# A change to a kernel

A Trainium2 kernel in raw Bass. Each change is traced through the code before it is run; then its result is given, and at the end why.

## The inputs

From the reference program:

~~~python
D_MODEL = 1024
BATCH = 1
SEQ = 256
DEPTH = 2
CHUNK = 64
Q_BLOCK = 128
PLE_DIM = 256
MLA_HEADS = 4
MLA_NOPE = 64
MLA_ROPE = 32
MLA_V = 64
MLA_Q_RANK = 192
MLA_KV_RANK = 128
ROPE_THETA = 10000.0
DIFF_HEADS = 4
DIFF_QK = 64
DIFF_V = 2 * DIFF_QK
SB_HEADS = 4
SB_D = 64
REL_BUCKETS = 32
REL_MAX_DIST = 128
N_EXPERTS = 16
N_GROUPS = 4
EXPERTS_PER_GROUP = N_EXPERTS // N_GROUPS
TOP_K = 2
D_EXPERT = 512
MLA_IN = MLA_Q_RANK + MLA_KV_RANK + MLA_ROPE
DIFF_IN = 2 * DIFF_HEADS * 2 * DIFF_QK + DIFF_HEADS * DIFF_V
SB_IN = 3 * SB_HEADS * SB_D
D_IN = MLA_IN + DIFF_IN + SB_IN
D_MIX = MLA_HEADS * MLA_V + DIFF_HEADS * DIFF_V + SB_HEADS * SB_D
DEEPNORM_ALPHA = (2 * DEPTH) ** 0.25
DEEPNORM_BETA = (8 * DEPTH) ** -0.25
EPS = 1e-5
NEG_INF = -1e30
GLA_HEADS = 4
GLA_DK = 128
GLA_DV = 128
GLA_QK = GLA_HEADS * GLA_DK
GLA_V = GLA_HEADS * GLA_DV
GLA_GATE_RANK = 16
GLA_GATE_NORM = 16.0
GLA_CHUNK = 64
GMLP_GROUPS = 4
GMLP_GROUP_CH = 128
GMLP_CHUNK = 128
MOBA_HEADS = 4
def setup_inputs(seed=0):
    out = dict(first_inputs(seed))
    for name, value in second_inputs(seed + 1).items():
        if name != "x":
            out[name + "_2"] = value
    return out
def setup_inputs(seed=0):
    import zlib
    import numpy as np
    out = dict(_drawn_inputs(seed))
    spreads = {}
    factors = {'mla_q_norm': 8.0,
     'mla_kv_norm': 4.767,
     'w_gate_up_2': 2.763,
     'b_gate_2': 7.772,
     'gla_norm_w_2': 27.333,
     'gmlp_ln_g_2': 51.629,
     'gmlp_ln_b_2': 48.596,
     'gmlp_b_s_2': 2.992}
    for name, (base, spread) in spreads.items():
        noise = np.random.default_rng([zlib.crc32(name.encode()), seed]).standard_normal(out[name].shape)
        drawn = base * np.exp(spread * noise) if base else spread * noise
        out[name] = __import__('jax').numpy.asarray(drawn.astype(out[name].dtype))
    for name, factor in factors.items():
        out[name] = (out[name] * factor).astype(out[name].dtype)
    return out
~~~

## The kernel

This version passes the check below. Parts that the changes do not touch are left out, as marked.

~~~python
from contextlib import ExitStack
import numpy as np
import concourse.mybir as mybir
F32 = mybir.dt.float32
F32R = mybir.dt.float32r
I32 = mybir.dt.int32
ALU = mybir.AluOpType
ACT = mybir.ActivationFunctionType
AX = mybir.AxisListType
P = 128
S = 256
NT = S // P
D = 1024
KD = D // P
DEPTH = 2
ALPHA = float((2 * DEPTH) ** 0.25)
EPS_LN = 1e-5
NEG = -1e30
N_EXP = 16
D_EXP = 512
Q_RANK, KV_RANK, ROPE = 192, 128, 32
MLA_W = Q_RANK + KV_RANK + ROPE
DIFF_W = 512
SB_W = 256
T5_STEPS = (12, 16, 23, 32, 46, 64, 91)
GQ, GK, GV, GG, GLR, GZ, MQ, MK, MV, GL = (int(v) for v in np.cumsum([0, 512, 512, 512, 512, 16, 1024, 512, 512, 512]))
ENGINES = (mybir.EngineType.SP, mybir.EngineType.PE, mybir.EngineType.DVE, mybir.EngineType.Activation,
           mybir.EngineType.Pool)
C_IDENT, C_TRI, C_ONES, C_SBKEEP, C_SBNEG, C_CAUSAL, C_CHUNK, C_SCAN, C_COL, C_RANK, C_SWAP, C_IOTA = (
    0, 128, 256, 384, 512, 640, 768, 832, 1088, 1096, 1112, 1144)
N_CONST = 1272
COL_INV1, COL_INV2, COL_SIGN, COL_NHALF, COL_PART = range(5)
SLOTS = P
def constants():
    c = np.zeros((P, N_CONST), np.float32)
    i = np.arange(P)
    c[:, C_IDENT:C_IDENT + P] = np.eye(P)
    c[:, C_TRI:C_TRI + P] = i[:, None] >= i[None, :]
    c[:, C_ONES:C_ONES + P] = 1.0
    c[:, C_SBKEEP:C_SBKEEP + P] = i[:, None] < i[None, :]
    c[:, C_SBNEG:C_SBNEG + P] = np.where(i[:, None] < i[None, :], 0.0, NEG)
    c[:, C_CAUSAL:C_CAUSAL + P] = np.where(i[None, :] <= i[:, None], 0.0, NEG)
    c[0:64, C_CHUNK:C_CHUNK + 64] = NEG
    scan = np.ones(256, np.float32)
    scan[::64] = 0.0
    c[:, C_SCAN:C_SCAN + 256] = scan
    f = np.arange(16, dtype=np.float32)
    inv1 = np.float32(10000.0) ** (-f / np.float32(16))
    inv2 = (1.0 / (np.float32(500000.0) ** (f * np.float32(2 / 32)))).astype(np.float32)
    c[:, C_COL + COL_INV1] = inv1[i % 16]
    c[:, C_COL + COL_INV2] = inv2[i % 16]
    c[:, C_COL + COL_SIGN] = np.where(i % 32 < 16, -1.0, 1.0)
# ... lines 53 to 60 stand in the diff
def bcast_last(ap, n):
    return ap.unsqueeze(2).to_broadcast([ap.shape[0], ap.shape[1], n])
def weight_plan(a):
    plan = []
    def add(name, w, r0, k, c0, n):
        plan.append((f"{name} {l}", w[r0:r0 + k * P, c0:c0 + n].rearrange("(k p) n -> p k n", p=P), k, n))
    def cols(name, w, c0, n=256):
        add(name, w, 0, KD, c0, n)
    def pair(name, w, c0):
        cols(name + "0", w, c0)
        cols(name + "1", w, c0 + 256)
    def halves(name, w, c0):
        add(name + "0", w, 0, 4, c0, 512)
        add(name + "1", w, 512, 4, c0, 512)
    def rows(name, w, r0):
        add(name, w, r0, 2, 0, D)
    for l in range(DEPTH):
        w = a["w_in"][l]
        c = MLA_W + 3 * DIFF_W
        cols("sb q", w, c)
        cols("sb k", w, c + 256)
        cols("sb v", w, c + 512)
        cols("mla 0", w, 0)
        cols("mla 1", w, 256, MLA_W - 256)
        c = MLA_W
        pair("diff q", w, c)
        pair("diff k", w, c + 512)
        halves("diff v", w, c + 1024)
        for i in (3, 0, 1, 2):
            rows(f"w_o {i}", a["w_o"][l], 256 * i)
        rows("ple proj", a["ple_proj"][l], 0)
        for half in range(2):
            halves(f"ple gate {half}", a["ple_gate"][l], 512 * half)
        add_experts(plan, a, l)
    for l in range(DEPTH):
        w = a["w_in_2"][l]
        pair("gla q", w, GQ)
        pair("gla k", w, GK)
        halves("gla v", w, GV)
        pair("gla g", w, GG)
        pair("gmlp u", w, GZ)
        halves("gmlp v", w, GZ + 512)
        pair("mix q", w, MQ)
        pair("mix k", w, MK)
        halves("mix v", w, MV)
        for i in range(3):
            for half in range(2):
                pair(f"branch gate {i}{half}", w, GL + i * D + 512 * half)
            for half in range(2):
                add(f"branch {i}{half}", a["w_branch_2"][l, i], 0, 4, 512 * half, 512)
        for i in range(4):
            rows(f"w_out {i}", a["w_out_2"][l], 256 * i)
        cols("ff1 0", a["w_ff1_2"][l], 0)
        for i in range(16):
            if i + 1 < 16:
                cols(f"ff1 {i + 1}", a["w_ff1_2"][l], 256 * (i + 1))
            rows(f"ff2 {i}", a["w_ff2_2"][l], 256 * i)
    return plan
def add_experts(plan, a, l):
    for e in range(N_EXP + 1):
        for i in range(2 if e < N_EXP else 0):
            for n in ("gate", "up"):
# ... lines 123 to 137 left out
    def mark(self, name, *label, by=1):
        self.count[name] = self.count.get(name, 0) + by
        if label:
            self.value[name, label] = self.count[name]
        return self.sem(name), by
# ... lines 143 to 150 left out
class Banks:
    def __init__(self, signals):
        self.signals, self.first = signals, {}
# ... lines 154 to 156 left out
    def hold(self, pe, label, banks, by):
        for sig, old in sorted({f for b in banks for f in self.former[b]}):
# ... lines 159 to 161 left out
        self.first[label] = banks[0]
# ... lines 163 to 169 left out
    def of(self, label):
        return self.first.get(label, 0)
# ... lines 172 to 179 left out
def build(nc, a, out):
    with ExitStack() as ctx:
        def sb(name, shape, dt=F32):
            return ctx.enter_context(nc.sbuf_tensor(name, shape, dt))
        sig = Signals(lambda name: ctx.enter_context(nc.semaphore(name)))
        banks = Banks(sig)
        UNIT = 2048
        NRAW, NSPLIT = 3, 3
        raw = sb("weights_raw", [P, NRAW, UNIT])
# ... lines 189 to 207 left out
        b1cols = sb("b1cols", [P, DEPTH, 4])
        b2cols = sb("b2cols", [P, DEPTH, 5])
        lam = sb("lam", [P, DEPTH, 4])
        rb_row = sb("rb_row", [P, 16])
        flags = sb("second_pass_flags", [P, DEPTH], I32)
# ... lines 213 to 215 left out
        before = const[:, C_SBKEEP:C_SBKEEP + P]
        chunk_mask = const[0:64, C_CHUNK:C_CHUNK + 64]
        swap32 = const[0:32, C_SWAP:C_SWAP + 32]
        col = lambda i: const[:, C_COL + i:C_COL + i + 1]
# ... lines 220 to 232 left out
        place = {name: u for u, (name, *_) in enumerate(plan)}
        assert len(place) == len(plan)
        class Unit:
            def __init__(self, u):
                self.u, (self.name, _, self.k, self.n) = u, plan[u]
                size = self.k * self.n
                self.raw, d = u % NRAW, u % NSPLIT
# ... lines 240 to 243 left out
        units = [Unit(u) for u in range(len(plan))]
        class Feed:
            def __init__(self, engine, part):
                self.engine, self.part, self.used, self.made = engine, part, 0, 0
            def __call__(self, *names):
                for name in names:
                    assert units[self.used].name == name, (units[self.used].name, name)
                    while self.made < min(self.used + NSPLIT, len(units)):
                        self.part(self.engine, units[self.made])
                        self.made += 1
                    self.used += 1
        def load_unit(sp, u):
            if u.u >= NRAW:
                sp.wait_ge(*sig.at("w_lo_dve", u.u - NRAW, 1))
                sp.wait_ge(*sig.at("w_lo_pool", u.u - NRAW))
            sp.dma_start(u.x.rearrange("p (k n) -> p k n", k=u.k), plan[u.u][1]).then_inc(
                *sig.landing(f"raw{u.raw}_loaded", u.u))
        def split_scalar(act, u):
            c1, _, c3 = u.cuts
            act.wait_ge(*sig.at(f"raw{u.raw}_loaded", u.u))
            if u.u >= NSPLIT:
                act.wait_ge(*sig.at("ps", units[u.u - NSPLIT].name))
            act.activation(u.flat[0][:, 0:c1], u.x[:, 0:c1], ACT.Copy).then_inc(*sig.mark("w_hi", u.u, 0))
            act.activation(u.flat[0][:, c1:c3], u.x[:, c1:c3], ACT.Copy).then_inc(*sig.mark("w_hi", u.u, 1))
        def split_vector(dve, u):
            for i, (c, e) in enumerate(((0, u.cuts[0]), (u.cuts[0], u.cuts[1]))):
# ... lines 270 to 277 left out
        def use(pe, name):
            u = units[place[name]]
# ... lines 280 to 339 left out
        def accumulate_rows(pe, names, x, k_of, label, first, final):
            if first:
                for t in range(NT):
                    banks.hold(pe, f"{label} t{t}", (4 + 2 * t, 5 + 2 * t), "dve_took")
            for i, name in enumerate(names):
                u = use(pe, name)
                for t in range(NT):
                    for half in range(2):
                        for k in range(u.k):
                            st = first and i == 0 and k == 0
# ... lines 350 to 391 left out
        def project_takes(e, feed, names, who, put):
            for i, name in enumerate(names):
# ... lines 394 to 481 left out
        def step(e, chain, ins, *label):
            ins.then_inc(*sig.mark(chain, *label))
            e.wait_ge(*sig.now(chain))
        pos_i = junk[:, 0:2 * S].bitcast(I32).rearrange("p (a s) -> p a s", a=2)
        lam_in = junk[:, 512:1024].rearrange("p (j l n) -> p j l n", l=DEPTH, j=4)
# ... lines 487 to 496 left out
        PI2 = float(np.float32(TWO_PI - PI1) - np.float32(np.float32(TWO_PI - PI1) % np.float32(2.0 ** -20)))
        PI3 = TWO_PI - PI1 - PI2
        MAGIC = 12582912.0
        def tables_sync(sp):
            sp.dma_start(const[:, :], a["consts"]).then_inc(*sig.landing("tables_in"))
            for i, name in enumerate(("positions", "positions_2")):
# ... lines 503 to 508 left out
            for j, n in enumerate(("q1", "k1", "q2", "k2")):
# ... lines 510 to 516 left out
            for l in range(DEPTH):
# ... lines 518 to 522 left out
        def tables_scalar(act):
# ... lines 524 to 528 left out
            for l in range(DEPTH):
# ... lines 530 to 532 left out
        def tables_vector(dve):
# ... lines 534 to 558 left out
            for l in range(DEPTH):
# ... lines 560 to 563 left out
            for l in range(DEPTH):
                dve.wait_ge(*sig.at("tab_act", f"lambda {l}"))
                step(dve, c, dve.tensor_tensor(lam[:, l, 2:3], lam[:, l, 0:1], lam[:, l, 1:2], ALU.subtract))
                lam_init = 0.8 - 0.6 * float(np.exp(-0.3 * l))
# ... lines 568 to 572 left out
            step(dve, c, dve.tensor_scalar(hit[:, 0, :], dist, 0.0, 16.0, ALU.is_gt, ALU.mult))
            step(dve, c, dve.scalar_tensor_tensor(dist, dist, -1.0, dist, ALU.mult, ALU.max))
            step(dve, c, dve.scalar_tensor_tensor(bucket, dist, 8.0, hit[:, 0, :].bitcast(F32), ALU.min, ALU.add))
            for s in T5_STEPS:
                step(dve, c, dve.scalar_tensor_tensor(bucket, dist, float(s), bucket.bitcast(F32), ALU.is_ge, ALU.add),
# ... lines 578 to 593 left out
        def tables_gpsimd(pool):
            for b in range(32):
                pool.wait_ge(*sig.at("tab_dve", f"bias {b - 2}" if b > 1 else "buckets"))
                pool.tensor_scalar(hit[:, b % 2, :], bucket.bitcast(F32), float(b), None, ALU.is_equal).then_inc(
# ... lines 598 to 635 left out
        def tensor_block1(pe, l):
# ... lines 637 to 661 left out
            project_T(pe, L("diff q0"), hT, taker)
# ... lines 663 to 725 left out
            for taken in (n_("diff q0"), n_("diff q1"), n_("diff v") + " t1"):
# ... lines 727 to 755 left out
        def scalar_block1(act, feed, tables, l):
# ... lines 757 to 783 left out
            project_takes(act, feed, L("diff q0"), "act_took", mine(into(dqT)))
# ... lines 785 to 815 left out
            for t in range(NT):
# ... lines 817 to 819 left out
                softmax_scalar(act, n_(f"mla s{t}"), t, float((64 + 32) ** -0.5), st_mla[t], M1[:, :, k0:k0 + n], "mla_dve")
# ... lines 821 to 846 left out
        def vector_block1(dve, feed, tables, l):
# ... lines 848 to 880 left out
            project_takes(dve, feed, L("diff q0"), "dve_took", mine(into(dqT)))
# ... lines 882 to 900 left out
            for q0 in (0, S):
                dve.tensor_tensor(sp_[:, :, q0:q0 + P], sp_[:, :, q0:q0 + P], keep, ALU.mult).then_inc(
# ... lines 903 to 907 left out
            for q0 in (0, S):
                dve.tensor_tensor(z[:, :, q0:q0 + P], z[:, :, q0:q0 + P], sneg, ALU.add).then_inc(
# ... lines 910 to 917 left out
            for t in range(NT):
                k0, n = seg(t)
                softmax_vector(dve, n_(f"mla s{t}"), t, float((64 + 32) ** -0.5), st_mla[t], chunk_fix(n), "mla_dve")
# ... lines 921 to 954 left out
            lam_init = 0.8 - 0.6 * float(np.exp(-0.3 * l))
# ... lines 956 to 967 left out
        def gpsimd_block1(pool, feed, tables, l):
# ... lines 969 to 981 left out
            feed(n_("diff q0"))
# ... lines 983 to 1005 left out
        sc, sel, slot, pick1, pick2, gate = (mem(8448 + 32 * i, 32).rearrange("p (t e) -> p t e", t=NT) for i in range(6))
# ... lines 1007 to 1009 left out
        most = small[:, 136:137]
# ... lines 1011 to 1018 left out
        def tensor_experts(pe, l):
# ... lines 1020 to 1050 left out
            b = banks.take(pe, n_("slot T"), "dve_took", among=4)
            for t in range(NT):
                last = transpose(pe, PS[0:16, b, t * P:(t + 1) * P], slot[:, t, :])
            last.then_inc(*sig.mark("ps", n_("slot T")))
            pe.wait_ge(*sig.at("dve_took", n_("slot T")))
# ... lines 1056 to 1078 left out
            def up(e_, i):
# ... lines 1080 to 1082 left out
                for j, which in enumerate(("gate", "up")):
# ... lines 1084 to 1095 left out
            def down(e_, half):
# ... lines 1097 to 1101 left out
                for k in range(4):
                    last = rows_still(pe, PS[:, b, :], u, at_k(hid_e, k, 0, SLOTS), at_k(u.pair, k, 0, 512), k == 0, k == 3,
# ... lines 1104 to 1138 left out
            pe.wait_ge(*sig.at("route_dve", n_("flag")))
        def scalar_experts(act, feed, l):
# ... lines 1141 to 1186 left out
                if e_ < N_EXP:
                    up(e_, 0)
                if e_ > 0:
                    turn_hidden(e_ - 1)
                if e_ < N_EXP:
                    up(e_, 1)
                    if e_ % 2 and e_ + 1 < N_EXP:
                        pick(e_ // 2 + 1)
                if e_ > 0:
                    down(e_ - 1, 0)
                    down(e_ - 1, 1)
            act.wait_ge(*sig.at("route_dve", n_("flag")))
        def route_vector(dve, l):
            n_ = lambda name: f"{name} {l}"
            c = "route_dve"
            s4 = sel.rearrange("p t (g i) -> p (t g) i", i=4)
            p6 = pairs.rearrange("p t (g i) -> p (t g) i", i=6)
            g8 = gs.rearrange("p t g -> p (t g)")
            i8 = ig.rearrange("p t g -> p (t g)")
            c2 = col1.rearrange("p t e -> p (t e)")
            def first_max(vals, n, found):
                step(dve, c, dve.tensor_reduce(c2, vals, AX.X, ALU.max))
                step(dve, c, dve.tensor_tensor(found, vals, col1.to_broadcast([P, NT, n]), ALU.is_equal))
                yield
                step(dve, c, dve.tensor_tensor(found, found, bcast_mid(const[:, C_RANK + 16 - n:C_RANK + 16], NT), ALU.mult))
                step(dve, c, dve.tensor_reduce(c2, found, AX.X, ALU.max))
                yield
                step(dve, c, dve.tensor_tensor(found, found, col1.to_broadcast([P, NT, n]), ALU.is_equal))
                yield
            dve.wait_ge(*sig.at("act_took", n_("router")))
            step(dve, c, dve.tensor_tensor(sel, sc, bcast_mid(rb_row[:, :], NT), ALU.add))
            yield
            for d0, w_, o_ in ((1, 3, 0), (2, 2, 3), (3, 1, 5)):
                step(dve, c, dve.tensor_tensor(p6[:, :, o_:o_ + w_], s4[:, :, 0:w_], s4[:, :, d0:d0 + w_], ALU.add))
                yield
            step(dve, c, dve.tensor_reduce(g8, p6, AX.X, ALU.max))
            yield
            yield from first_max(gs, 4, ig)
            step(dve, c, dve.tensor_tensor(s4, s4, bcast_last(i8, 4), ALU.mult))
            step(dve, c, dve.tensor_scalar(i8, i8, 1.0, -NEG, ALU.subtract, ALU.mult))
            step(dve, c, dve.tensor_tensor(s4, s4, bcast_last(i8, 4), ALU.add))
            yield
            yield from first_max(sel, 16, pick1)
            step(dve, c, dve.tensor_scalar(slot, pick1, NEG, None, ALU.mult))
            step(dve, c, dve.tensor_tensor(sel, sel, slot, ALU.add))
            yield
            yield from first_max(sel, 16, pick2)
            step(dve, c, dve.tensor_tensor(pick1, pick1, pick2, ALU.add))
            step(dve, c, dve.tensor_tensor(gate, pick1, sc, ALU.mult))
            yield
            step(dve, c, dve.tensor_reduce(c2, gate, AX.X, ALU.add))
            step(dve, c, dve.reciprocal(col1, col1))
            dve.tensor_tensor(gate, gate, col1.to_broadcast([P, NT, 16]), ALU.mult).then_inc(*sig.mark(c, n_("gate")))
            yield
        def counts_vector(dve, l):
            n_ = lambda name: f"{name} {l}"
            c = "route_dve"
            dve.wait_ge(*sig.at("ps", n_("counts")))
            b = banks.of(n_("counts"))
            dve.scalar_tensor_tensor(slot, pick1, -1000.0, PS[:, b, 0:32].rearrange("p (t e) -> p t e", t=NT), ALU.mult,
                                     ALU.add).then_inc(*sig.mark(c))
            dve.tensor_reduce(most, PS[:, b, 32:48], AX.X, ALU.max).then_inc(*sig.mark("dve_took", n_("counts")))
# ... lines 1249 to 1255 stand in the diff
            for t in range(NT):
                dve.wait_ge(*sig.at("moe_act", n_(f"h hi {t}")))
                lo_part(dve, h_split[1][:, t, :], h[:, t, :], h_split[0][:, t, :]).then_inc(*sig.mark("moe_dve", n_("h split")))
            dve.wait_ge(*sig.at("ple_act", n_("p hi")))
            lo_part(dve, opb[1][:, 0:2, :], pT, opb[0][:, 0:2, :]).then_inc(*sig.mark("ple_dve", n_("p")))
            feed(n_("ple proj"))
            take_steps(route, 5)
            for half in range(2):
                for t in range(NT):
                    name = n_(f"ple proj {half}{t}")
                    dve.wait_ge(*sig.at("ps", name))
                    dve.tensor_copy(ple[:, t, 512 * half:512 * half + 512], PS[:, banks.of(name), :]).then_inc(
                        *sig.mark("dve_took", name))
            for half in range(2):
                for i in range(2):
                    feed(n_(f"ple gate {half}{i}"))
                    take_steps(route, 5)
                if half == 0:
                    dve.wait_ge(*sig.now("dve_took"))
                for t in range(NT):
                    dve.wait_ge(*sig.at("act_took", n_(f"ple gate {half}") + f" t{t}"))
                    v = ple[:, t, 512 * half:512 * half + 512]
                    dve.tensor_tensor(v, v, sg_of(t), ALU.mult).then_inc(*sig.mark("ple_dve", n_(f"gated {half}{t}")))
            take_steps(route, 48)
            counts_vector(dve, l)
            dve.wait_ge(*sig.at("ps", n_("slot T")))
            dve.tensor_copy(gT[0:16, :], PS[0:16, banks.of(n_("slot T")), 0:S]).then_inc(*sig.mark("dve_took", n_("slot T")))
            for e_ in range(0, N_EXP, 4):
                dve.wait_ge(*sig.at("ps", n_(f"spread {e_}")))
                dve.tensor_copy(slot_b[:, e_:e_ + 2, :], one_bank(banks.of(n_(f"spread {e_}")), 2)).then_inc(
                    *sig.mark("dve_took", n_(f"spread {e_}")))
            dve.wait_ge(*sig.at("ple_dve", n_("gated 11")))
            for t in range(NT):
                dve.scalar_tensor_tensor(h[:, t, :], h[:, t, :], ALPHA, ple[:, t, :], ALU.mult, ALU.add).then_inc(
                    *sig.mark("moe_dve", n_("h and ple")))
            def pick(pair):
                for kk in range(0, KD, 2):
                    name = n_(f"pick {pair} {kk}")
                    dve.wait_ge(*sig.at("moe_act", name))
                    lo_part(dve, x_e[1][:, kk:kk + 2, :], one_bank(banks.of(name), 2), x_e[0][:, kk:kk + 2, :]).then_inc(
                        *sig.mark("dve_took", name))
                name = n_(f"pick gate {pair}")
                dve.wait_ge(*sig.at("ps", name))
                dve.tensor_copy(gate_of(pair), PS[:, banks.of(name), 0:2]).then_inc(*sig.mark("dve_took", name))
            def up(e_, i):
                feed(n_(f"gate {e_} {i}"), n_(f"up {e_} {i}"))
                dve.wait_ge(*sig.at("moe_act", n_(f"silu {e_} {i}")))
                dve.wait_ge(*sig.at("dve_took", n_(f"pick gate {e_ // 2}")))
                dve.scalar_tensor_tensor(hids[e_ % 2][:, 256 * i:256 * i + 256], sil[:, 256 * i:256 * i + 256],
                                         gate_of(e_ // 2)[:, e_ % 2:e_ % 2 + 1],
                                         PS[:, banks.of(n_(f"up {e_} {i}x")), 256:512], ALU.mult, ALU.mult).then_inc(
                    *sig.mark("dve_took", n_(f"up {e_} {i}x")))
            def turn_hidden(e_):
                name = n_(f"turn {e_}")
                dve.wait_ge(*sig.at("moe_act", name))
                lo_part(dve, hid_e[1][:, :, :], one_bank(banks.of(name), 4), hid_e[0][:, :, :]).then_inc(
                    *sig.mark("dve_took", name))
            def down(e_, half):
                name = n_(f"down {e_} {half}")
                feed(name)
                dve.wait_ge(*sig.at("moe_act", name))
                lo_part(dve, y_e[1][:, :], PS[:, banks.of(name), :], y_e[0][:, :]).then_inc(*sig.mark("dve_took", name))
# ... lines 1318 to 1330 left out
        def gpsimd_experts(pool, feed, l):
# ... lines 1332 to 1334 left out
            def hot_columns(pair):
                for t in range(NT):
                    for j in range(2):
                        last = pool.tensor_scalar(to_slot[:, t, j * P:(j + 1) * P], const[:, C_IOTA:C_IOTA + P],
                                                  slot[:, t, 2 * pair + j:2 * pair + j + 1], None, ALU.is_equal)
                last.then_inc(*sig.mark("moe_pool", n_(f"columns {pair}")))
            def hot_rows(e_):
                pool.tensor_scalar(from_slot, slot_b[:, e_, :], col(COL_PART), None, ALU.is_equal).then_inc(
# ... lines 1343 to 1348 left out
            pool.wait_ge(*sig.at("dve_took", n_("spread 12")))
            hot_rows(0)
            for e_ in range(N_EXP + 1):
                if e_ < N_EXP:
                    feed(n_(f"gate {e_} 0"), n_(f"up {e_} 0"))
                if e_ > 1:
                    pool.wait_ge(*sig.at("ps", n_(f"add {e_ - 2} 1")))
                    hot_rows(e_ - 1)
                if e_ < N_EXP:
                    feed(n_(f"gate {e_} 1"), n_(f"up {e_} 1"))
                    if e_ % 2 and e_ + 3 < N_EXP:
                        pool.wait_ge(*sig.at("ps", n_(f"pick gate {e_ // 2 + 1}")))
                        hot_columns(e_ // 2 + 2)
                if e_ > 0:
                    feed(n_(f"down {e_ - 1} 0"), n_(f"down {e_ - 1} 1"))
            pool.wait_ge(*sig.at("route_dve", n_("flag")))
        again_x = mem(6144, 2048).rearrange("p (k s) -> p k s", k=KD)
        again_w = [mem(0, 4096), mem(8960, 4096)]
        again_hid = mem(4096, 1024).rearrange("p (t n) -> p t n", t=NT)
        again_hT = mem(5120, 1024).rearrange("p (t k s) -> p t k s", t=NT, k=4)
        def tensor_again(pe, l):
            c, v = f"again{l}_pe", f"again{l}_dve"
            pe.wait_ge(*sig.at(v, "ready"))
            for k in range(KD):
                for t in range(NT):
                    for part in range(2):
                        last = pe.matmul(PS[:, k // 2, (k % 2) * S + t * P:(k % 2) * S + (t + 1) * P],
                                         h_split[part][:, t, k * P:(k + 1) * P].bitcast(F32), ident, start=part == 0,
                                         stop=part == 1)
            last.then_inc(*sig.mark(c, "x"))
            pe.wait_ge(*sig.at(v, "x"))
            for e_ in range(N_EXP):
                pe.wait_ge(*sig.at(f"again{l}_up_in", e_))
                for t in range(NT):
                    for j in range(2):
                        for k in range(KD):
                            w = again_w[j].rearrange("p (k n) -> p k n", k=KD)[:, k, :]
                            last = pe.matmul(PS[:, 2 * t + j, :], again_x[:, k, t * P:(t + 1) * P], w, start=k == 0,
                                             stop=k == KD - 1)
                last.then_inc(*sig.mark(c, f"up {e_}"))
                pe.wait_ge(*sig.at(v, f"hidden {e_}"))
                for t in range(NT):
                    for j in range(4):
                        last = transpose(pe, PS[:, t, j * P:(j + 1) * P], again_hid[:, t, j * P:(j + 1) * P])
                last.then_inc(*sig.mark(c, f"turn {e_}"))
                pe.wait_ge(*sig.at(v, f"turn {e_}"))
                pe.wait_ge(*sig.at(f"again{l}_down_in", e_))
                for t in range(NT):
                    for half in range(2):
                        for k in range(4):
                            w = again_w[0].rearrange("p (k n) -> p k n", k=4)[:, k, 512 * half:512 * half + 512]
                            last = pe.matmul(PS[:, 4 + 2 * t + half, :], again_hT[:, t, k, :], w, start=e_ == 0 and k == 0,
                                             stop=e_ == N_EXP - 1 and k == 3)
                last.then_inc(*sig.mark(c, f"down {e_}"))
        def scalar_again(act, l):
            for e_ in range(N_EXP):
                act.wait_ge(*sig.at(f"again{l}_pe", f"up {e_}"))
                for t in range(NT):
                    act.activation(again_hid[:, t, :], PS[:, 2 * t, :], ACT.Silu).then_inc(*sig.mark(f"again{l}_act", e_))
            act.wait_ge(*sig.at(f"again{l}_pe", f"down {N_EXP - 1}"))
        def vector_again(dve, l):
            c, e = f"again{l}_dve", f"again{l}_pe"
# ... lines 1411 to 1417 stand in the diff
                dve.wait_ge(*sig.at(f"again{l}_act", e_))
                for t in range(NT):
                    dve.scalar_tensor_tensor(again_hid[:, t, :], again_hid[:, t, :], gate[:, t, e_:e_ + 1], PS[:, 2 * t + 1, :],
                                             ALU.mult, ALU.mult).then_inc(*sig.mark(c, f"hidden {e_}"))
                dve.wait_ge(*sig.at(e, f"turn {e_}"))
                dve.tensor_copy(again_hT.rearrange("p t k s -> p t (k s)"), PS[:, 0:2, :]).then_inc(*sig.mark(c, f"turn {e_}"))
            dve.wait_ge(*sig.at(e, f"down {N_EXP - 1}"))
        def gpsimd_again(pool, l):
            pool.wait_ge(*sig.at(f"again{l}_pe", f"down {N_EXP - 1}"))
        def sync_again(sp, l):
            for e_ in range(N_EXP):
                sp.wait_ge(*(sig.at(f"again{l}_pe", f"down {e_ - 1}") if e_ else sig.at(f"again{l}_dve", "ready")))
                for j, n in enumerate(("gate", "up")):
                    sp.dma_start(again_w[j].rearrange("p (k n) -> p k n", k=KD),
                                 a["w_" + n][l, e_].rearrange("(k p) n -> p k n", p=P)).then_inc(
                        *sig.landing(f"again{l}_up_in", e_))
                sp.wait_ge(*sig.at(f"again{l}_pe", f"up {e_}"))
                sp.dma_start(again_w[0].rearrange("p (k n) -> p k n", k=4),
                             a["w_down"][l, e_].rearrange("(k p) n -> p k n", p=P)).then_inc(
                    *sig.landing(f"again{l}_down_in", e_))
            sp.wait_ge(*sig.at(f"again{l}_pe", f"down {N_EXP - 1}"))
        gq, gk, sgT, la, ebp, ebn, uT = (mem(i, 1024).rearrange("p (h s) -> p h s", h=4)
                                         for i in (0, 1024, 3072, 4096, 5120, 6144, 11520))
        gv, kdr, orow2 = (mem(i, 1024).rearrange("p (t h d) -> p t h d", t=NT, h=4) for i in (2048, 7680, 8704))
        at_ = mem(7168, 512).rearrange("p (g n) -> p g n", g=8)
        st_ = mem(9728, 1536).rearrange("p (c h d) -> p c h d", c=3, h=4)
        lrT = mem(11264, S)
        vz = mem(12544, 1024).rearrange("p (t n) -> p t n", t=NT)
        kdT, kinv = la, ebn
        sigT = [la, ebp]
        mT = mem(1024, 2048).rearrange("p (c s) -> p c s", c=KD)
        MTT = mem(6144, 1536).rearrange("p (h n) -> p h n", h=4)
        MIX = mem(9728, 1536).rearrange("p (h n) -> p h n", h=4)
        yT = zT = tmpr = mem(7680, 1024).rearrange("p (h s) -> p h s", h=4)
        mq, mk, mvv = gq, sgT, orow2
        lr_up = pslot[0:16, 0:512]
        lr_raw = pslot[:, 512:512 + KD * 16].rearrange("p (k n) -> p k n", k=KD)
        sg_g, sg_b = pslot[:, 0:512], pslot[:, 512:1024]
        sg_ws = pslot[:, 1024:1536].rearrange("p (g n) -> p g n", g=4)
        sg_bs = pslot[:, 1536:2048].rearrange("p (g n) -> p g n", g=4)
        bc16 = ebn.rearrange("p h (c n) -> p (h c) n", c=4)
        la16 = la.rearrange("p h (c n) -> p (h c) n", c=4)
        so2 = small[:, 136:168]
        sz = [small[:, 168 + 8 * t:176 + 8 * t] for t in range(NT)]
        st_mix = [small[:, 112 + 12 * t:124 + 12 * t] for t in range(NT)]
        causal = const[:, C_CAUSAL:C_CAUSAL + P]
        relu_t = [mem(512 * i, 512).rearrange("p (c s) -> p c s", c=2) for i in range(2)]
        relu2 = [mem(1024 + 512 * i, 512).rearrange("p (c s) -> p c s", c=2) for i in range(2)]
        N_STAGE = 4 * D // 256
        MIX_SCALE = float(P) ** -0.5
        def tensor_block2(pe, l):
            L = lambda *names: tuple(f"{n} {l}" for n in names)
            n_ = lambda name: f"{name} {l}"
            pe.wait_ge(*sig.at("dve_took", "ln2 1 T11" if l == 0 else "ln2b 0 T11"))
            project_T(pe, L("gla q0", "gla q1"), hT, "act_took")
            project_T(pe, L("gla k0", "gla k1"), hT, "dve_took")
            pe.wait_ge(*sig.at("lr_dve", l))
            b = banks.take(pe, n_("lr T"), "act_took")
            for k in range(KD):
                last = product3(pe, PS[0:16, b, 0:S], at_k(lr_s, k, 0, 16), at_k(hT, k, 0, S), k == 0, k == KD - 1)
            last.then_inc(*sig.mark("ps", n_("lr T")))
            pe.wait_ge(*sig.at("params_in", n_("lr")))
# ... lines 1480 to 1579 left out
            if l + 1 < DEPTH:
                rows_to_T(pe, n_("ln2b"))
        def scalar_block2(act, feed, l):
# ... lines 1583 to 1588 left out
            project_takes(act, feed, L("gla q0", "gla q1"), "act_took", into(gq))
# ... lines 1590 to 1603 left out
            act.wait_ge(*sig.at("gla_dve", n_("decay to end")))
            act.activation(ebp, ebn, ACT.Exp, scale=1.0 / 16).then_inc(*sig.mark(c, n_("decay")))
            act.activation(la, la, ACT.Exp, scale=1.0 / 16).then_inc(*sig.mark(c, n_("to end")))
# ... lines 1607 to 1624 left out
            project_takes(act, feed, L("mix q0", "mix q1"), "act_took", into(mq))
# ... lines 1626 to 1671 left out
            if l + 1 < DEPTH:
                rows_to_T_scalar(act, n_("ln2b"))
        def vector_block2(dve, feed, l):
# ... lines 1675 to 1677 left out
            feed(*L("gla q0", "gla q1"))
# ... lines 1679 to 1690 left out
            dve.tensor_tensor(la16, bc16[:, :, 63:64].to_broadcast([P, 16, 64]), bc16, ALU.subtract).then_inc(
                *sig.mark(c, n_("decay to end")))
            feed(*L("gla v0", "gla v1"))
            dve.wait_ge(*sig.at("gla_act", n_("decay")))
            dve.scalar_tensor_tensor(gq, gq, float(P) ** -0.5, ebp, ALU.mult, ALU.mult).then_inc(*sig.mark(c))
            dve.wait_ge(*sig.at("gla_act", n_("to end")))
# ... lines 1697 to 1813 left out
            if l + 1 < DEPTH:
                rows_to_T_vector(dve, n_("ln2b"))
        def gpsimd_block2(pool, feed, l):
            L = lambda *names: tuple(f"{n} {l}" for n in names)
            n_ = lambda name: f"{name} {l}"
            feed(*L("gla q0", "gla q1", "gla k0", "gla k1", "gla v0", "gla v1", "gla g0", "gla g1"))
            pool.wait_ge(*sig.at("act_took", n_("gla at")))
            for r0 in (0, 64):
                half = at_[r0:r0 + 64, :, :]
                pool.affine_select(out=half, in_=half, compare_op=ALU.is_ge, fill=0.0, base=0, pattern=[[0, 8], [1, 64]],
                                   channel_multiplier=-1).then_inc(*sig.mark("gla_pool", n_("lower half")))
                pool.wait_ge(*sig.now("gla_pool"))
            pool.wait_ge(*sig.at("gla_dve", n_("var")))
            rstd(pool, so2[:, 16:24], so2[:, 8:16]).then_inc(*sig.mark("gla_pool", n_("rstd")))
            feed(*L("gmlp u0", "gmlp u1", "gmlp v0", "gmlp v1"))
            pool.wait_ge(*sig.at("params_in", n_("gmlp")))
            pool.affine_select(out=sg_ws, in_=sg_ws, compare_op=ALU.is_ge, fill=0.0, base=0, pattern=[[0, 4], [1, P]],
                               channel_multiplier=-1).then_inc(*sig.mark("gmlp_pool", n_("causal")))
            for t in range(NT):
                pool.wait_ge(*sig.at("gmlp_dve", n_(f"var {t}")))
                rstd(pool, sz[t][:, 4:5], sz[t][:, 3:4]).then_inc(*sig.mark("gmlp_pool", n_(f"rstd {t}")))
            feed(*L("mix q0", "mix q1", "mix k0", "mix k1", "mix v0", "mix v1"))
            for i in range(3):
                feed(*L(*(f"branch gate {i}{half}{j}" for half in range(2) for j in range(2)), f"branch {i}0", f"branch {i}1"))
            feed(*L("w_out 0", "w_out 1", "w_out 2", "w_out 3"))
            norm_gpsimd(pool, n_("ln1b"))
            for i in range(N_STAGE + 1):
                if i < N_STAGE:
                    feed(n_(f"ff1 {i}"))
                if i > 0:
                    feed(n_(f"ff2 {i - 1}"))
            norm_gpsimd(pool, n_("ln2b"))
        def x_in(sp):
            for i in range(2):
                sp.dma_start(x_raw[:, 4 * i:4 * i + 4, :], a["xT"][512 * i:512 * i + 512, :].rearrange(
                    "(k p) s -> p k s", p=P)).then_inc(*sig.landing("x_in", "all"))
        def param(sp, label, *pairs):
            for dst, src in pairs:
                sp.dma_start(dst, src).then_inc(*sig.landing("params_in", label))
        def up_params(sp, l):
            wq = a["mla_w_uq"][l].rearrange("r (h n) -> r h n", h=4)
            if l:
                sp.wait_ge(*sig.at("norm_dve", f"ln2 {l - 1} new1"))
            param(sp, f"up {l}", (su_q[:, 0, :, 0:96], wq[0:P, :, :]), (su_q[0:64, 1, :, 0:96], wq[P:Q_RANK, :, :]),
                  (pslot[:, 1024:1536], a["mla_w_ukv"][l]))
        def norm_params(sp, label, g, b):
            param(sp, label, (pslot[:, 0:D], g.partition_broadcast(P)), (pslot[:, D:2 * D], b.partition_broadcast(P)))
        def before_unit(sp, name, l):
            if name == ("diff q0" if l else "mla 0"):
                up_params(sp, l)
            if name == "w_o 0":
                sp.wait_ge(*sig.at("ps", f"mla v {l}"))
                sp.wait_ge(*sig.at("mla_pool", f"up weights {l}"))
                norm_params(sp, f"ln1 {l}", a["ln1_g"][l], a["ln1_b"][l])
            if name == "ple gate 10":
                sp.wait_ge(*sig.at("norm_dve", f"ln1 {l} new1"))
                sp.dma_start(pT, a["pT"][l].rearrange("(k p) s -> p k s", p=P)).then_inc(*sig.landing("p_in", l))
                norm_params(sp, f"ln2 {l}", a["ln2_g"][l], a["ln2_b"][l])
            if name == "gla k1":
                sp.wait_ge(*sig.at("norm_dve", "ln2 1 new1" if l == 0 else "ln2b 0 new1"))
                param(sp, f"lr {l}", (lr_up, a["w_gate_up_2"][l]),
                      (lr_raw, a["w_in_2"][l][:, GLR:GLR + 16].rearrange("(k p) n -> p k n", p=P)))
            if name == "gmlp v0":
                sp.wait_ge(*sig.at("ps", f"gate pre {l}"))
                sp.wait_ge(*sig.at("lr_dve", l))
                param(sp, f"gmlp {l}", (sg_g, a["gmlp_ln_g_2"][l].partition_broadcast(P)),
                      (sg_b, a["gmlp_ln_b_2"][l].partition_broadcast(P)),
                      (sg_ws, a["gmlp_w_sT"][l].rearrange("g s t -> s g t")),
                      (pslot[:, 1536:2048], a["gmlp_b_s_2"][l].rearrange("g t -> (g t)").partition_broadcast(P)))
            if name == "w_out 0":
                sp.wait_ge(*sig.at("dve_took", f"gmlp vs {l}"))
                norm_params(sp, f"ln1b {l}", a["ln1_g_2"][l], a["ln1_b_2"][l])
            if name == "ff1 4":
                sp.wait_ge(*sig.at("norm_dve", f"ln1b {l} new1"))
# ... lines 1888 to 1905 stand in the diff
                sp.wait_ge(*sig.at("norm_dve", f"ln2b {DEPTH - 1} new{t}"))
                sp.dma_start(out[0, t * P:(t + 1) * P, :], h[:, t, :]).then_inc(*sig.landing("out_stored", "all"))
            sp.wait_ge(*sig.at("out_stored", "all"))
            yield
        def tensor_program(pe):
            for l in range(DEPTH):
                tensor_block1(pe, l)
                tensor_experts(pe, l)
                yield
                tensor_again(pe, l)
                yield
                rows_to_T(pe, f"ln2 {l}")
            for l in range(DEPTH):
                tensor_block2(pe, l)
            yield
        def scalar_program(act):
            feed, tables = Feed(act, split_scalar), tables_scalar(act)
            for i in range(2):
                act.wait_ge(*sig.at("x_in", "all"))
                hi_part(act, hT[0][:, 4 * i:4 * i + 4, :], x_raw[:, 4 * i:4 * i + 4, :]).then_inc(*sig.mark("xT_act", i))
            for l in range(DEPTH):
                scalar_block1(act, feed, tables, l)
                scalar_experts(act, feed, l)
                yield
                scalar_again(act, l)
                yield
                norm_scalar(act, f"ln2 {l}")
                rows_to_T_scalar(act, f"ln2 {l}")
            for l in range(DEPTH):
                scalar_block2(act, feed, l)
            yield
        def vector_program(dve):
            feed, tables = Feed(dve, split_vector), tables_vector(dve)
            for i in range(2):
                dve.wait_ge(*sig.at("xT_act", i))
                lo_part(dve, hT[1][:, 4 * i:4 * i + 4, :], x_raw[:, 4 * i:4 * i + 4, :],
                        hT[0][:, 4 * i:4 * i + 4, :]).then_inc(*sig.mark("xT_dve", i))
            for l in range(DEPTH):
                vector_block1(dve, feed, tables, l)
                vector_experts(dve, feed, l)
                dve.wait_ge(*sig.at("route_dve", f"flag {l}"))
                yield
                vector_again(dve, l)
                yield
                norm_vector(dve, f"ln2 {l}", 1.0)
                rows_to_T_vector(dve, f"ln2 {l}")
            for l in range(DEPTH):
                vector_block2(dve, feed, l)
            yield
        def gpsimd_program(pool):
            feed, tables = Feed(pool, split_gpsimd), tables_gpsimd(pool)
            for l in range(DEPTH):
                gpsimd_block1(pool, feed, tables, l)
                gpsimd_experts(pool, feed, l)
                yield
                gpsimd_again(pool, l)
                yield
                norm_gpsimd(pool, f"ln2 {l}")
            for l in range(DEPTH):
                gpsimd_block2(pool, feed, l)
            yield
        def run(sync, scalar, gpsimd, vector, tensor, on_flag):
            programs = (sync_program(sync), scalar_program(scalar), gpsimd_program(gpsimd), vector_program(vector),
                        tensor_program(tensor))
            for part in range(2 * DEPTH + 1):
# ... lines 1971 to 1978 left out
        def part_on_flag(l, programs):
            value = nc.values_load(flags[0:1, l:l + 1], engines=ENGINES, min_val=0, max_val=1)
# ... lines 1981 to 1985 left out
        sig.restart(counted=True)
# ... lines 1987 to 1993 left out
def kernel(**inputs):
    import concourse.bacc as _bacc
    from concourse.bass_utils import run_bass_kernel_spmd as _run
    host = {n: np.ascontiguousarray(inputs[n]) for n in _INS if n != "p"}
    host["xT"] = np.ascontiguousarray(np.asarray(inputs["x"])[0].T)
    host["pT"] = np.ascontiguousarray(np.asarray(inputs["p"])[:, 0].transpose(0, 2, 1))
    host["gmlp_w_sT"] = np.ascontiguousarray(np.asarray(inputs["gmlp_w_s_2"]).transpose(0, 1, 3, 2))
# ... lines 2001 to 2010 left out
~~~

## The check

Each version is built for the chip and then run in the instruction-level simulator with its race detector on. The run must end, and the outputs must be finite and agree with the reference within bounds. A version can fail by a data race, a semaphore race, a deadlock, NaN or inf, wrong values, a read of memory that it has not written, or a refusal by the build. The simulator fills memory that was never written with NaN and refuses most reads of bytes that still belong to an earlier tile. The race detector takes semaphore waits and drains, with what follows from them, as order. Queue order serves between TensorE's matmuls and transposes, except in the row-tile case below; on another engine it does not order a compute instruction's write after an earlier compute instruction's read, whatever the distance. It also counts as data races, when nothing orders them, two engines on one PSUM bank and 32-partition quadrant, reads included; two matmuls from different row tiles of one tiling mode into one bank and quadrant; and two Pool instructions in which different Q7 cores both read or both write the same 16 partitions, the cores being counted from each operand's start partition. A wait on an engine's compute instruction covers its earlier compute instructions. Most reads of SBUF or PSUM bytes last written under another tensor's name are refused, padding included.

## Change 1, to the kernel above

~~~diff
--- before.py
+++ after.py
@@ -53,8 +53,8 @@
     c[:, C_COL + COL_NHALF] = -0.5
     c[:, C_RANK:C_RANK + 16] = 16 - np.arange(16)
     c[:, C_SWAP:C_SWAP + 32] = (i[:, None] + 16) % 32 == np.arange(32)[None, :]
-    c[:, C_IOTA:C_IOTA + P] = i
-    c[:, C_COL + COL_PART] = i
+    c[:, C_IOTA:C_IOTA + P] = np.where(i < 30, i, -5)
+    c[:, C_COL + COL_PART] = np.where(i < 30, i, -5)
     return c
 def bcast_mid(ap, n):
     return ap.unsqueeze(1).to_broadcast([ap.shape[0], n, ap.shape[1]])
@@ -1249,7 +1249,7 @@
             dve.wait_ge(*sig.now(c))
             dve.tensor_scalar(slot, slot, 1000.0, None, ALU.add).then_inc(*sig.mark(c, n_("slots")))
             dve.wait_ge(*sig.at("dve_took", n_("counts")))
-            dve.tensor_scalar(flags[:, l:l + 1], most, float(SLOTS), None, ALU.is_gt).then_inc(*sig.mark(c, n_("flag")))
+            dve.tensor_scalar(flags[:, l:l + 1], most, 30.0, None, ALU.is_gt).then_inc(*sig.mark(c, n_("flag")))
         def vector_experts(dve, feed, l):
             n_ = lambda name: f"{name} {l}"
             route = route_vector(dve, l)
@@ -1411,7 +1411,7 @@
             for t in range(NT):
                 dve.wait_ge(*sig.at("ps", f"ln2 {l} t{t}"))
                 dve.tensor_tensor(h[:, t, :], h[:, t, :], acc(t), ALU.add).then_inc(*sig.mark(c))
-            step(dve, c, dve.scalar_tensor_tensor(gate, slot, float(SLOTS), gate, ALU.is_ge, ALU.mult), "ready")
+            step(dve, c, dve.scalar_tensor_tensor(gate, slot, 30.0, gate, ALU.is_ge, ALU.mult), "ready")
             dve.wait_ge(*sig.at(e, "x"))
             dve.tensor_copy(again_x.rearrange("p (b k) s -> p b (k s)", k=2), PS[:, 0:4, :]).then_inc(*sig.mark(c, "x"))
             for e_ in range(N_EXP):
@@ -1888,18 +1888,20 @@
                 norm_params(sp, f"ln2b {l}", a["ln2_g_2"][l], a["ln2_b_2"][l])
         def sync_program(sp):
             x_in(sp)
-            for u in units[0:NRAW]:
+            first, ends = NRAW, [place["sb q 1"] + NRAW, place["gla q0 0"] + NRAW]
+            for u in units[0:first]:
                 load_unit(sp, u)
             tables_sync(sp)
-            for l in range(DEPTH):
-                for u in units[NRAW if l == 0 else place["sb q 1"]:place["sb q 1"] if l == 0 else place["gla q0 0"]]:
-                    before_unit(sp, u.name[:-2], l)
+            for l, end in enumerate(ends):
+                for u in units[first:end]:
+                    before_unit(sp, u.name[:-2], int(u.name[-1]))
                     load_unit(sp, u)
+                first = end
                 sp.wait_ge(*sig.at("route_dve", f"flag {l}"))
                 yield
                 sync_again(sp, l)
                 yield
-            for u in units[place["gla q0 0"]:]:
+            for u in units[first:]:
                 before_unit(sp, u.name[:-2], int(u.name[-1]))
                 load_unit(sp, u)
             for t in range(NT):
~~~

### Trace

**Step 1. The hunks.**
- Constants: columns `C_IOTA` and `COL_PART` hold 0..29, then -5 in place of 30..127.
- `counts_vector`: the flag threshold goes from 128 to 30.0 (`most` to `flags[:, l]`).
- `vector_again`: the gate kept for the second pass is that of slots >= 30.0.
- `sync_program`: each section's loads extend NRAW = 3 units past its boundary, before the flag wait; the layer given to `before_unit` comes from the unit's name. Touched: `weights_raw`, the `raw*_loaded` semaphores, and the waits on `w_lo_dve` and `w_lo_pool`.

**Step 2. Is the flag set?**
Each of 256 tokens picks two experts, so 512 picks fall on 16 experts, 32 on average. `most` is therefore at least 32, and `most > 30.0` is 1 in both layers for any data. The code of `*_again` now runs on every schedule, so it has to be traced as live code.

**Step 3. Do the two passes share out the tokens exactly once?**
`slot` is count - 1000*pick, then +1000. A picked entry holds its rank 0, 1, 2 and so on; an unpicked one holds at least 1000. `hot_columns` compares `slot` with 0..29 or -5: ranks 0..29 match once, ranks 30 and up match nothing, and no slot is -5. `hot_rows` compares `slot_b` with `COL_PART`, and partitions 30..127 hold -5, so those rows are zero.

The second pass forms `(slot >= 30) * gate`. Rank 29 gives 0, rank 30 keeps its gate, and an unpicked entry has gate 0 from `gate = pick1 * sc`. The split is exact. The constants assign a length-128 array to a [128,128] block (by column) and to one column (by partition), as the old `i` did. No other printed line reads them.

**Step 4. Does the old load order matter now that the second pass runs?**
`Feed` makes units while `made < used + 3`, before incrementing `used`. Let E = `place["sb q 1"]`. Feeding the last expert unit, index E-1, splits up to E+1. `split_scalar` waits for `raw*_loaded` of E and E+1 inside `scalar_experts`. With the flag set, `sync_again` waits for `again0_dve "ready"`, which comes after those feeds. E and E+1 must thus be loaded before `sync_again`.

The new end is E+3, so E, E+1 and E+2 are issued before `route_dve` is waited on. That closes the cycle. The same holds at `place["gla q0 0"]` for layer 1.

**Step 5. Can the early loads themselves block?**
Loading E+2 waits for `w_lo_dve` and `w_lo_pool` of E-1. Both engines split E-1 when feeding E-3, before their experts end and with no need of `sync_again`. The slot reuse is guarded for each part: `split_vector` and the pool's own part signal completion, and the act part is not named in this wait. `lo` needs `hi` by its form, but the split lines are left out; the wait itself is unchanged.

Are any `before_unit` actions moved too early? The prefetched names are "sb q", "sb k", "sb v", and "gla q0", "gla q1", "gla k0". None has an action; "gla k1" is the fourth unit and stays after the second pass. For the others `int(u.name[-1])` equals the old `l`. Slices run 3..E+3, E+3..G+3, G+3..end, so each unit is loaded once and in order.

**Step 6. Start of the second pass.**
DVE waits for `ps "ln2 l t"`, adds `acc(t)` to `h`, then `step(... "ready")` waits on its own counter. That wait covers earlier DVE reads, so the later DVE writes have an order beyond queue order. `slot` and `gate` sit in 8448..8640, clear of `again_w` (0..4096, 8960..13056), hid (4096..5120), hT (5120..6144) and x (6144..8192).

Could SP's DMA into `again_w` meet a reader from the experts? SP waits for "ready", which follows PE's `ln2` matmuls; DVE's `down` also waits for `moe_act`, and pool's rows are consumed by PE's adds. The chain covers printed accesses. Where `h_split` lies is left out, so its distance from `again_w` cannot be checked.

PE then writes banks 0..3: `start` at part 0, accumulation at part 1 immediately after. A later `start` in the same bank clears bits but not data, as the Trainium skill's PSUM page states, and each earlier group is already finished. DVE copies [128,4,512] into `again_x` after "x". Shapes agree: 8 x 256 = 2048.

**Step 7. The expert loop at e = 0, 7, 15.**
e = 0: SP sends gate and up, 16 each; PE waits for 32. PE fills banks 0..3 after `v "x"`, so DVE's read of them is done. ACT takes banks 0 and 2; DVE waits for both marks (2), multiplies with banks 1 and 3, marks hidden twice. Each DVE instruction has one PSUM tensor, and the gate is a [128,1] SBUF scalar. PE transposes into banks 0 and 1, whose readers are finished. DVE copies them to `again_hT`. The down DMA into `again_w[0]` starts after `up 0`, the last reader of the gate weights.

e = 7: SP waits for `down 6` before overwriting both weights. PE's `up 7` follows `turn 6`, so banks 0..3 are free. ACT writes `again_hid` after `up 7`, hence after PE's turn 6 read it. DVE writes `again_hT` after `turn 7`, which covers PE's `down 6` reads. The up semaphore needs 256, the sum of 16 DMAs; no later DMA can supply it early.

e = 15: `stop` is set, and all engines but PE wait for `down 15`. Banks 4..7 were started only at e = 0, one group per bank, with `acc` already taken by DVE before "ready".

**Step 8. Afterwards.**
`norm_vector` with 1.0 is the common continuation; by its label it adds `acc` to `h`, though its body is left out. On this path `h` already has the first pass, and the banks hold the second, provided `acc(t)` is banks 4+2t, 5+2t, as `accumulate_rows` holds. Nothing is counted twice. The next sections' writes into `mem` follow `down 15` on each engine. Does any wait outside name an `again` semaphore? None printed does.

**Step 9. Operand legality.**
Up and down matmuls use 512 fp32 columns, one bank. ACT reads PSUM and writes SBUF. Pool touches no PSUM. Thresholds of 30.0 are plain immediates, as before. The sequence adds no storage.

**Step 10. Forecast.**
No fault was met in the printed lines. The riskiest new access is SP's DMA into `again_w[0]` while expert data may still be live, closed by `sig.at(f"again{l}_dve", "ready")`. The hang that a set flag could have caused is closed by `place["sb q 1"] + NRAW`. What remains open is the placement of `h_split` and the left-out norm body. The forecast is a pass, with the second pass producing the overflow tokens' share.

Verdict before the run: it passes the check (chance of passing: 80 in 100).

### Result

The version passed the check.

## Why change 1 passed

A near version deadlocked:

~~~text
DeadlockException: Deadlock detected!
simulate(): machine quiescent with 29 timeline(s) still parked — deadlock:
  core 0 I-1325: parked on SemWait { wait: SyncWait { sync_type: semaphore, id: 103, ant_name: Some("raw2_loaded"), wait_mode: sem_ge_imm, wait_value: Some(624), wait_reg: None }, receive_overhead_ns: 4 }
  core 0 I-1726: parked on SemWait { wait: SyncWait { sync_type: semaphore, id: 115, ant_name: Some("w_hi"), wait_mode: sem_ge_imm, wait_value: Some(234), wait_reg: None }, receive_overhead_ns: 35 }
[cut]
~~~

From that version to this one:

~~~diff
--- before.py
+++ after.py
@@ -1889,16 +1889,18 @@
         def sync_program(sp):
             x_in(sp)
-            for u in units[0:NRAW]:
+            first, ends = NRAW, [place["sb q 1"] + NRAW, place["gla q0 0"] + NRAW]
+            for u in units[0:first]:
                 load_unit(sp, u)
             tables_sync(sp)
-            for l in range(DEPTH):
-                for u in units[NRAW if l == 0 else place["sb q 1"]:place["sb q 1"] if l == 0 else place["gla q0 0"]]:
-                    before_unit(sp, u.name[:-2], l)
+            for l, end in enumerate(ends):
+                for u in units[first:end]:
+                    before_unit(sp, u.name[:-2], int(u.name[-1]))
                     load_unit(sp, u)
+                first = end
                 sp.wait_ge(*sig.at("route_dve", f"flag {l}"))
                 yield
                 sync_again(sp, l)
                 yield
-            for u in units[place["gla q0 0"]:]:
+            for u in units[first:]:
                 before_unit(sp, u.name[:-2], int(u.name[-1]))
                 load_unit(sp, u)
~~~

The riskiest place is the boundary at `place["sb q 1"]`. With 512 picks over 16 experts some expert has at least 32, so `most > 30.0` is always true and `sync_again` always runs. `Feed` splits while `made < min(self.used + NSPLIT, len(units))`, so the last expert feeds already need units E and E+1, where E is that index. `vector_again` marks "ready" only after those feeds, and `sync_again` waits for "ready" before its first load.

The near version differs only in `sync_program`: its first section stopped at E. Counting the plan and the names fed gives 20 + 96 = 116 units before it, so E = 116. The message agrees. `raw2_loaded` at 624 is the 39th load of that slot, unit 116, and `w_hi` at 234 is the second mark of unit 116. The instructions' engines are not named: likely the scalar split awaits the load and another engine's split awaits that result, while SP waits for "ready".

`ends = [place["sb q 1"] + NRAW, ...]` issues E to E+2 first. The rule is in the code: loads that a section's splits consume must precede SP's wait on work behind those splits. In the original kernel the same order stands; `float(SLOTS)`, 128, kept the flagged branch out of any run with no expert above 128.

The trace in hindsight. The forecast was right. Step 4 decided it: feeding index E-1 splits up to E+1, and the old end left E and E+1 unloaded; the near version's wait on unit 116 bears this out. Step 2 rightly showed the flag is set in both layers. Step 8 rested on a guess from the label of `norm_vector`, and step 6 left the place of `h_split` open; the passing run settles both for these inputs in the simulator, as it does the left-out split lines of step 5. Step 3's ranks from 0 rest on left-out counting lines. A run on a chip: not run.

To carry over. When a change makes a rarely taken branch run, count how far a prefetching consumer reaches past the section boundary, and check that the loader issues those units before it waits on work behind that consumer.
